# A change to a kernel

A Trainium2 kernel in Tile. Each change is traced through the code before it is run; then its result is given, and at the end why.

## The inputs

From the reference program:

~~~python
D_MODEL = 1024
BATCH = 1
SEQ = 256
DEPTH = 2
DEC_BATCH = 8
DEC_SEQ = 4
PAST_LEN = 2048
PAGE_SIZE = 128
N_MIXERS = 2
N_GDN_LAYERS = (DEPTH + 1) // 2
N_SSM_LAYERS = DEPTH // 2
CONV_WIDTH = 4
EPS = 1e-6
GDN_QK_HEADS = 8
GDN_V_HEADS = 16
GDN_HEAD_DIM = 128
GDN_QK_DIM = GDN_QK_HEADS * GDN_HEAD_DIM
GDN_V_DIM = GDN_V_HEADS * GDN_HEAD_DIM
GDN_CONV_DIM = 2 * GDN_QK_DIM + GDN_V_DIM
GDN_PROJ = GDN_CONV_DIM + GDN_V_DIM + 2 * GDN_V_HEADS
GDN_CHUNK = 64
SSM_D_INNER = 2 * D_MODEL
SSM_HEAD_DIM = 64
SSM_HEADS = SSM_D_INNER // SSM_HEAD_DIM
SSM_GROUPS = 4
SSM_STATE = 128
SSM_CONV_DIM = SSM_D_INNER + 2 * SSM_GROUPS * SSM_STATE
SSM_PROJ = SSM_D_INNER + SSM_CONV_DIM + SSM_HEADS
SSM_CHUNK = 64
FFN_HIDDEN = ((-(-8 * D_MODEL // 3) + 255) // 256) * 256
kernel_name = "hybrid_gdn_ssd_adaln_decode_step"
~~~

The reference program's inputs, by name, type and shape:

~~~text
x_prompt: float32 [1, 256, 1024]
x_sample: float32 [8, 4, 1024]
c_prompt: float32 [1, 1024]
c_sample: float32 [8, 1024]
state_gdn: float32 [1, 8, 16, 128, 128]
state_gdn_conv: float32 [1, 8, 3, 4096]
state_ssm: float32 [1, 8, 32, 64, 128]
state_ssm_conv: float32 [1, 8, 3, 3072]
w_mod: float32 [2, 1024, 6144]
b_mod: float32 [2, 6144]
norm_mix: float32 [2, 1024]
norm_ffn: float32 [2, 1024]
norm_final: float32 [1024]
gdn_w_in: float32 [1, 1024, 6176]
gdn_conv_w: float32 [1, 4, 4096]
gdn_a_log: float32 [1, 16]
gdn_dt_bias: float32 [1, 16]
gdn_norm: float32 [1, 128]
gdn_w_out: float32 [1, 2048, 1024]
ssm_w_in: float32 [1, 1024, 5152]
ssm_conv_w: float32 [1, 4, 3072]
ssm_conv_b: float32 [1, 3072]
ssm_a_log: float32 [1, 32]
ssm_dt_bias: float32 [1, 32]
ssm_d: float32 [1, 32]
ssm_norm: float32 [1, 2048]
ssm_w_out: float32 [1, 2048, 1024]
ffn_w_gate_up: float32 [2, 1024, 5632]
ffn_w_down: float32 [2, 2816, 1024]
~~~

## The kernel

This version passes the check below. Parts that the changes do not touch are left out, as marked.

~~~python
from contextlib import ExitStack, contextmanager
import concourse.bass as bass
import concourse.tile as tile
from concourse import mybir
from concourse._compat import with_exitstack
F32 = mybir.dt.float32
F32R = mybir.dt.float32r
I32 = mybir.dt.int32
AF = mybir.ActivationFunctionType
ALU = mybir.AluOpType
ADD, SUB, MUL, MIN, MAX = ALU.add, ALU.subtract, ALU.mult, ALU.min, ALU.max
P = 128
NP_ = 256
NS = 32
NT = NP_ + NS
NB = 8
DM = 1024
KD = DM // P
# ... lines 19 to 22 left out
def tile_hybrid_step(ctx: ExitStack, tc: tile.TileContext, I, O):
    nc = tc.nc
    V, S, G, T, SY = nc.vector, nc.scalar, nc.gpsimd, nc.tensor, nc.sync
    const = ctx.enter_context(tc.tile_pool(name="const", bufs=1))
    wp = ctx.enter_context(tc.tile_pool(name="wp", bufs=1))
    psd = ctx.enter_context(tc.tile_pool(name="psd", bufs=3, space=bass.MemoryType.PSUM))
    psm = ctx.enter_context(tc.tile_pool(name="psm", bufs=2, space=bass.MemoryType.PSUM))
    half = []
    pss = ctx.enter_context(tc.tile_pool(name="pss", bufs=1, space=bass.MemoryType.PSUM))
    dram = ctx.enter_context(tc.tile_pool(name="dram", bufs=1, space=bass.MemoryType.DRAM))
    def pm(shape, name, tag="f"):
        if tag == "m" and half:
            if len(half) == 1:
                half.append(psm.tile([P, 512], F32, tag="m", name=name))
                t = half[1][:, 0:256]
            else:
                t = half.pop()[:, 256:512]
        else:
            t = psm.tile([P, 512], F32, tag=tag, name=name)
        n = 1
        for s in shape[1:]:
            n *= s
        v = t[:shape[0], :n]
        if len(shape) == 3:
            v = v.rearrange("p (a b) -> p a b", a=shape[1])
        elif len(shape) == 4:
            v = v.rearrange("p (a b c) -> p a b c", a=shape[1], b=shape[2])
        return v
    def mm(out, lhsT, rhs, start=True, stop=True):
        return T.matmul(out, lhsT=lhsT, rhs=rhs, start=start, stop=stop)
    def burst(calls):
        first = calls[0]()
        with tc.issue_after(first.ins), tc.high_priority(offset=4000):
            for c in calls[1:]:
                c()
    def stt(out, a, s, b, o0, o1):
        return V.scalar_tensor_tensor(out=out, in0=a, scalar=s, in1=b, op0=o0, op1=o1)
    def tt(out, a, b, op):
        V.tensor_tensor(out=out, in0=a, in1=b, op=op)
    def ts(out, a, s1, s2, o0, o1=ALU.bypass):
        V.tensor_scalar(out=out, in0=a, scalar1=s1, scalar2=s2, op0=o0, op1=o1)
# ... lines 64 to 68 left out
    def cp(out, a):
        S.activation(out=out, in_=a, func=AF.Copy)
    ident = const.tile([P, P], F32, name="ident")
# ... lines 72 to 81 left out
    G.memset(ident, 0.0)
    sel(ident, [[-1, P]], 0, 1, ALU.not_equal, 1.0)
    csT = const.tile([P, KD, 32], F32, name="csT")
# ... lines 85 to 94 left out
    for m, b0, c0, c1 in ((mS[:, 0, :], -1, 1, -1), (mS[:, 1, :], 0, 1, -1), (lstS[:, :], -1, -1, 1)):
        mv = m.rearrange("p (b t) -> p b t", t=4)
        sel(m, [[c0, P]], b0, c1)
# ... lines 98 to 105 left out
    x = const.tile([P, KD, NT], F32, name="x")
    hh = const.tile([P, KD, NT], F32R, name="hh")
    hl = const.tile([P, KD, NT], F32R, name="hl")
# ... lines 109 to 118 left out
        return wp.tile([P, 1024], F32, tag="raw", name=name, bufs=6)
    def sqt(name):
        return wp.tile([P, NT], F32, tag="sq", name=name, bufs=3)
    spare = []
    def mod_steps(l, s, m):
        pmod = pss.tile([P, 256], F32, tag="s", name=f"mod{l}{s}")
        rs_ = []
        for k in range(KD):
            r = spare.pop(0)() if spare else raw_tile(f"wm{l}{s}{k}")
            SY.dma_start(r, I["w_mod"][l, k * P:(k + 1) * P, s * DM:(s + 1) * DM])
            rs_.append(r)
            if k % 2:
                burst([lambda q=q, k=k, r=r_: mm(pmod[32 * q:32 * q + 32, :], csT[:, k, :], r[:, 256 * q:256 * q + 256],
                                                 start=(k == 1), stop=(k == KD - 2))
# ... lines 133 to 139 left out
        for h in range(2):
            T.transpose(pt[:, h, :], mt[:, h * P:(h + 1) * P], ident)
        tt(m.rearrange("p (q h) r -> p h q r", h=2),
           pt.rearrange("p h (q r) -> p h q r", q=4)[:, :, :, 0:9],
           bmodT[:, l, s, :].rearrange("p (q h) -> p h q", h=2).unsqueeze(3).to_broadcast([P, 2, 4, 9]), ADD)
        if s in (1, 4):
            nw = nmix(l) if s == 1 else nffn(l)
            stt(m, m, 1.0, nw.unsqueeze(2).to_broadcast([P, KD, 9]), ADD, MUL)
        yield
    mod = {(l, s): const.tile([P, KD, 9], F32, name=f"modT{l}{s}") for l in range(2) for s in range(6)}
    todo = []
    def queue_mods(l, ss_):
        for s in ss_:
            todo.append(mod_steps(l, s, mod[l, s]))
    done = [0]
    def fill(n=1):
        while n > 0 and todo:
# ... lines 157 to 160 left out
            except StopIteration:
                todo.pop(0)
# ... lines 163 to 166 left out
    class Norm:
        def add(self, k):
# ... lines 169 to 174 left out
            if k < KD - 1:
# ... lines 176 to 187 left out
        def apply(self, A, B, u=None, W=None, c0=0, at=()):
            r = None if u is not None else self.rstd()
            t = sqt("hs")[:, 0:256].rearrange("p (k t) -> p k t", k=KD)
            t4 = t.rearrange("p k (b t) -> p k b t", t=4)
            xs = (x if u is None else u)[:, :, NP_:NT].rearrange("p k (b t) -> p k b t", t=4)
            bc = lambda a: a[:, :, 1:9].unsqueeze(3).to_broadcast([P, KD, NB, 4])
            tt(t4, xs, bc(A), MUL)
            if u is None:
                tt(t, t, r[:, NP_:NT].unsqueeze(1).to_broadcast([P, KD, NS]), MUL)
            tt(t4, t4, bc(B), ADD)
            cp(hh[:, :, NP_:NT], t)
            tt(hl[:, :, NP_:NT], t, hh[:, :, NP_:NT].bitcast(F32), SUB)
            for k in range(KD):
                for i, a_ in enumerate(at):
                    if a_ == k:
                        load_early(W, c0, 4 * i, 4)
                if u is None:
                    v = sqt("hu")[:, 0:NP_]
                    stt(v, x[:, k, 0:NP_], A[:, k, 0:1], r[:, 0:NP_], MUL, MUL)
                    h = act(hh[:, k, 0:NP_], v, AF.Identity, bias=B[:, k, 0:1])
                    last = stt(hl[:, k, 0:NP_], v, B[:, k, 0:1], hh[:, k, 0:NP_].bitcast(F32), ADD, SUB)
                else:
                    v = u[:, k, 0:NP_]
                    ts(v, v, A[:, k, 0:1], B[:, k, 0:1], MUL, ADD)
                    cp(hh[:, k, 0:NP_], v)
                    tt(hl[:, k, 0:NP_], v, hh[:, k, 0:NP_].bitcast(F32), SUB)
# ... lines 214 to 220 left out
    def residual(k, ps, gt):
        stt(x[:, k, 0:NP_], ps[:, 0:NP_], gt[:, k, 0:1], x[:, k, 0:NP_], MUL, ADD)
        u = wp.tile([P, NS], F32, tag="ru", name="ru", bufs=2)
        tt(u.rearrange("p (b t) -> p b t", t=4), ps[:, NP_:NT].rearrange("p (b t) -> p b t", t=4),
           gt[:, k, 1:9].unsqueeze(2).to_broadcast([P, NB, 4]), MUL)
        tt(x[:, k, NP_:NT], x[:, k, NP_:NT], u, ADD)
    def chunk_load(W, c0, k0, nk, off=100):
        r = raw_tile("rw")
        n = nk * 256
        SY.dma_start(r[:, :n].rearrange("p (k c) -> p k c", c=256),
                     W[k0 * P:(k0 + nk) * P, c0:c0 + 256].rearrange("(k p) c -> p k c", p=P))
        wh = wp.tile([P, 1024], F32R, tag="wh", name="wh", bufs=4)
        wl = wp.tile([P, 1024], F32R, tag="wl", name="wl", bufs=2)
        with tc.high_priority(offset=off):
# ... lines 235 to 238 left out
    def load_early(W, c0, k0, nk):
        early[c0, k0] = chunk_load(W, c0, k0, nk, 0)
    def dense_chunk(ps, W, c0, k0, nk, kr, xh, xl):
        wh, wl = early.pop((c0, k0), None) or chunk_load(W, c0, k0, nk)
# ... lines 243 to 248 left out
                mm(ps[m], wh[:, o:o + P], xl[:, kk, :], start=False, stop=(kk == kr[1] - 1))
            yield
    def dense_g(ps, W, c0, nK, xh, xl):
        ps.extend(psd.tile([P, NT], F32, tag="d", name="pd") for _ in range(2))
        for k0 in range(0, nK, 4):
            yield from dense_chunk(ps, W, c0, k0, min(4, nK - k0), (0, nK), xh, xl)
    def dense(W, c0, nK, xh, xl):
        ps = []
# ... lines 257 to 262 stand in the diff
        done = [0] * len(work)
        for i in range(1, top + 1):
            for w, (g, n, off) in enumerate(work):
                while done[w] * top < i * n:
                    done[w] += 1
                    if off:
                        with tc.high_priority(offset=off):
                            next(g, None)
                    else:
                        next(g, None)
        for g, _, off in work:
            for _ in g:
                pass
    def mix(a, na, b, nb):
        j = 0
        for i in range(na):
            next(a, None)
            yield
            while (j + 1) * na <= (i + 1) * nb:
# ... lines 282 to 284 left out
        yield from a
        yield from b
    def take(g, n):
        for _ in range(n):
            next(g, None)
            yield
    def urgent(g, off):
        while True:
# ... lines 293 to 298 left out
    def mods(n):
        for _ in range(n):
            fill(1)
            yield
    def chain_gens(*gens):
        for g in gens:
            yield from g
    def plan(text, kinds):
        gens, n = [], 0
        for w in text.split():
            make, steps = kinds[w[0]]
            gens.append(make(int(w[1:])))
            n += steps or int(w[1:])
        return chain_gens(*gens), n
    def load32(W, c0):
        r = raw_tile("rw32")
        rv = r[:, :KD * 32].rearrange("p (k c) -> p k c", c=32)
        SY.dma_start(rv, W[:, c0:c0 + 32].rearrange("(k p) c -> p k c", p=P))
# ... lines 317 to 325 left out
    def dense32(W, c0, xh, xl):
        ps = psd.tile([P, NT], F32, tag="d", name="pd")
        whv, wlv = early.pop((c0, 32), None) or load32(W, c0)
        for k in range(KD):
            mm(ps, whv[:, k, :], xh[:, k, :], start=(k == 0), stop=False)
            mm(ps, wlv[:, k, :], xh[:, k, :], start=False, stop=False)
            mm(ps, whv[:, k, :], xl[:, k, :], start=False, stop=(k == KD - 1))
# ... lines 333 to 350 left out
    def softplus(sp, y, n, nm):
# ... lines 352 to 359 left out
        V.reciprocal(out=q, in_=q)
# ... lines 361 to 375 left out
    class Conv:
# ... lines 377 to 381 left out
        def flush(self):
            if self.late is not None:
                g, o = self.late
                self.late = None
                po = pm([P, P], "po")
                T.transpose(po, o.rearrange("p k y -> p (k y)"), ident)
                ot = hcs[2 + g % 2]
                cp(ot, po)
                for k in range(4):
                    c0 = g * 512 + k * P
                    SY.dma_start(self.out_p[:, c0:c0 + P], ot[32 * k:32 * k + 3])
                    SY.dma_start(self.out_s[:, :, c0:c0 + P].rearrange("b s c -> (b s) c"), ot[32 * k + 3:32 * k + 27])
        def group(self, g):
            sp = self.sp
            ht = hcs[g % 2]
            for k in range(4):
                c0 = g * 512 + k * P
                SY.dma_start(ht[32 * k:32 * k + 24], self.hist_src[:, :, c0:c0 + P].rearrange("b s c -> (b s) c"))
            ph = pm([P, P], "ph")
            T.transpose(ph, ht, ident)
            h = sp.tile([P, 4, 24], F32, tag="hist", name="hist", bufs=2)
            cp(h, ph.rearrange("p (k y) -> p k y", y=32)[:, :, 0:24])
            o = sp.tile([P, 4, 32], F32, tag="cvo", name="cvo", bufs=2)
            G.memset(o[:, :, 27:32], 0.0)
            self.live[g] = [h, o, 0]
        def block(self, ps, c):
# ... lines 408 to 432 left out
            self.flush()
# ... lines 434 to 454 left out
    def out_proj(W, parts, nK, xh, xl, gt, nrm):
        for k0s in parts:
            ks = range(k0s[0], k0s[1], 4)
            wide = 2 if k0s[1] < nK and len(parts) == 2 and k0s[1] == 12 else 1
            for p0 in range(0, 4, wide):
                pairs = range(p0, p0 + wide)
                ps = {p_: [psd.tile([P, NT], F32, tag="d", name="pd"),
                           pm([P, NT], "pd4", "m") if p_ % 2 and not half else psd.tile([P, NT], F32, tag="d", name="pd")]
                      for p_ in pairs}
                for k0 in ks:
                    for p_ in pairs:
                        for m, _ in enumerate(dense_chunk(ps[p_], W, 256 * p_, k0, min(4, k0s[1] - k0), k0s, xh, xl)):
                            if k0 == ks[-1]:
                                with tc.high_priority(offset=100 if nrm is final[0] else 0):
                                    residual(2 * p_ + m, ps[p_][m], gt)
                                if k0s[1] == nK:
                                    nrm.add(2 * p_ + m)
                            yield
    def gdn(gt1, nrm):
        W = I["gdn_w_in"][0]
        gst = ExitStack()
        half.append(0)
        gp = gst.enter_context(tc.tile_pool(name="gp", bufs=1))
        sp = gst.enter_context(tc.tile_pool(name="gsp", bufs=2))
# ... lines 479 to 490 left out
        pba = dense32(W, 6144, hh, hl)
        ba = p0.tile([32, 384], F32, name="ba")
        cp(ba[:, 0:NP_], pba[0:32, 0:NP_])
        cp(ba[:, NP_:384].rearrange("p (q t) -> p q t", q=4),
           pba[0:32, NP_:NT].unsqueeze(1).to_broadcast([32, 4, NS]))
        pb = pm([P, 3, 32], "pb", "m")
        for i in range(3):
            T.transpose(pb[:, i, :], ba[:, i * P:(i + 1) * P], ident[:32, :32])
        gb = gp.tile([P, 3, 32], F32, name="gb")
        ts(gb[:, :, 0:16], pb[:, :, 0:16], -1.0, None, MUL)
        tt(gb[:, :, 16:32], pb[:, :, 16:32], dtb.unsqueeze(1).to_broadcast([P, 3, 16]), ADD)
# ... lines 502 to 505 left out
        tt(g, gb[:, :, 16:32], nea.unsqueeze(1).to_broadcast([P, 3, 16]), MUL)
# ... lines 507 to 509 left out
        for q in range(4):
            s = slice(32 * q, 32 * q + 32)
            for d, src in ((gA, g[s, 2, :]), (bA, beta[s, 2, :]), (nA, gb[s, 2, 0:16])):
                V.tensor_copy(d[s].rearrange("p (r e) -> p r e", r=2),
# ... lines 514 to 532 left out
        for c in range(2):
            T.transpose(pcx[:, c, :], cumT[:, c * P:(c + 1) * P], ident[:16, :16])
        T.transpose(pcx[:, 2, 0:4], cumST, ident[:4, :4])
        mm(pcx[:, 2, 8:12], lstS, gA)
        cum = gp.tile([P, 2, 16], F32, name="cum")
        V.tensor_copy(cum, pcx[:, 0:2, :])
# ... lines 539 to 541 left out
        V.tensor_copy(cumA, pcx[:, 2, 0:4])
# ... lines 543 to 560 left out
        kqt = [pjt(F32, f"kq{j}") for j in range(8)]
        kq = lambda c, j, x: kqt[j][:, (2 * c + x) * P:(2 * c + x + 1) * P]
# ... lines 563 to 580 left out
            mh = gp.tile([P, 1], F32, name=f"mh{h}")
            act(junk, perm[h], AF.Copy, accum=mh)
            ts(em[:, h, :], ec[:, 1, 16:20], mh, None, MUL)
        vsr = gp.tile([P, 4, 4, NS], F32, name="vsr")
        zsm = gp.tile([P, 2, 2, 4, NS], F32, name="zsm")
        cv = Conv(sp, cwg, I["state_gdn_conv"][0], 32, O[3][0, 0], O[7][0], False)
        def sumsq(x, o, src):
            act(junk, src, AF.Square, accum=ss[:, x, o:o + 1])
        zss, vts = {}, {}
# ... lines 590 to 596 stand in the diff
            zss[j] = zs
# ... lines 598 to 630 stand in the diff
                for x_ in range(2):
                    o = 512 * h + 16 * (h if x_ == 0 else 1 - h)
                    G.tensor_copy(
                        km[:, o:o + 528].rearrange("p (b y) -> p b y", y=132)[:, :, 0:128].rearrange(
                            "p b (q t) -> p b q t", q=4)[:, :, :, 0:4],
                        kqs[:, r, x_, :, 16 * h:16 * h + 16].rearrange("p q (b t) -> p b q t", t=4))
            pa = pss.tile([P, 2, 256], F32, tag="s", name="spa")
            ss_ = []
            for b in range(NB):
                s0 = raw_tile("s0")
                SY.dma_start(s0.rearrange("p (h v) -> p h v", h=8),
                             I["state_gdn"][0, b, 8 * r:8 * r + 8].rearrange("h k v -> k h v"))
                ss_.append(s0)
                if b % 2:
                    burst([lambda q=q, b=b_: mm(pa[32 * q:32 * q + 32, b // 4, :], km[:, b * P + 32 * q:b * P + 32 * q + 32],
                                                ss_[b][:, 256 * q:256 * q + 256], start=(b == 1), stop=(b == NB - 2))
                           for b_ in (b, b - 1) for q in range(4)])
                yield
            cp(KSQ[:, r].rearrange("p x e v -> p x (e v)"), pa)
        with tc.tile_pool(name="gp1", bufs=1) as p1:
            big = lambda tag, name, n=1024: p1.tile([P, n], F32, tag=tag, name=name)
            v32 = lambda a: a.rearrange("p (n i) -> p n i", i=32)
            Kt = [big(f"kt{c}", "Kt", 1056)[:, 0:1024].rearrange("p (h k) -> p h k", h=8) for c in range(2)]
# ... lines 654 to 658 left out
            def decay_steps():
                nbv = nb.rearrange("p c h -> p (c h)")
                for h in range(2):
                    ns = slice(16 * h, 16 * h + 16)
                    tt(D[:, ns], D[:, ns], nbv[:, ns].unsqueeze(2).to_broadcast([P, 16, 32]), ADD)
                    yield
                    ts(D[:, ns], D[:, ns], 0.0, None, MIN)
                    act(D[:, ns], D[:, ns], AF.Exp)
                    yield
                act(elS, cbs.rearrange("p i (q b t) -> p i q b t", q=4, t=4)[:, :, :, :, 3], AF.Exp)
                for i in range(4):
                    ts(cbs[:, i, :], cbs[:, i, :], nA[:, i:i + 1], 0.0, ADD, MIN)
                    if i % 2:
                        yield
                act(cbs, cbs, AF.Exp)
# ... lines 674 to 698 stand in the diff
                sumsq(0, 16 + r, pk[:, r, :])
            cp(KA, pk)
            ts(ss[:, 0], ss[:, 0], EPS, None, ADD)
            newton_rsqrt(gp, rs, ss[:, 0, :], 18, "n18")
            for c in range(2):
                tt(Kt[c], Kt[c], rs[:, 8 * c:8 * c + 8].unsqueeze(2).to_broadcast([P, 8, P]), MUL)
                for jg in range(2):
                    pk = pm([P, 4, P], "pkb")
                    for i in range(4):
                        T.transpose(pk[:, i, :], Kt[c][:, 4 * jg + i, :], ident)
                    for i in range(4):
                        cp(kq(c, 4 * jg + i, 0), pk[:, i, :])
            tt(KA, KA, rs[:, 16:18].unsqueeze(2).to_broadcast([P, 2, P]), MUL)
            pk = pm([P, 2, P], "pkc")
            for r in range(2):
                T.transpose(pk[:, r, :], KA[:, r, :], ident)
            cp(kqs[:, :, 0].rearrange("p r q t -> p r (q t)"), pk)
            Gd = p1.tile([P, 16, 32], F32, name="Gd")
            for c in range(2):
                for jg in range(2):
                    pg = pm([P, 4, P], "pg")
                    for i in range(4):
                        k_ = kq(c, 4 * jg + i, 0)
                        mm(pg[:, i, :], k_, k_)
                    for b in range(4):
                        s = slice(32 * b, 32 * b + 32)
                        o = 8 * c + 4 * jg
                        tt(Gd[s, o:o + 4, :], pg[s, :, s], strict32[s].unsqueeze(1).to_broadcast([32, 4, 32]), MUL)
# ... lines 727 to 730 left out
            V.transpose(out=Lt, in_=D.rearrange("p n i -> p i n"))
# ... lines 732 to 734 left out
            for jj in range(31):
                n, w = 31 - jj, jj + 1
                tm = p1.tile([P, 256], F32, tag="ftm", name="ftm")
                tv = tm[:, 0:n * w].rearrange("p (i c) -> p i c", c=w)
                tt(tv, Lt[:, jj + 1:32, jj:jj + 1].to_broadcast([P, n, w]),
                   X[:, jj:jj + 1, 0:w].to_broadcast([P, n, w]), MUL)
                tt(X[:, jj + 1:32, 0:w], X[:, jj + 1:32, 0:w], tv, SUB)
            V.transpose(out=Ydc.rearrange("p n i -> p i n"), in_=X)
            V.transpose(out=Ync.rearrange("p n i -> p i n"), in_=X.rearrange("p i c -> p c i"))
            kms = [big(f"kt{r}", f"kms{r}", 1056) for r in range(2)]
# ... lines 745 to 751 stand in the diff
            sumsq(1, 16 + r, pk[:, r, :])
        ts(ss[:, 1], ss[:, 1], EPS, None, ADD)
        newton_rsqrt(gp, rq, ss[:, 1, :], 18, "n18")
        ts(rq, rq, 128.0 ** -0.5, None, MUL)
        tt(rq2, rq, rq, MUL)
        p2 = gst.enter_context(tc.tile_pool(name="gp2", bufs=2))
        ogt = {}
        def c1(n):
# ... lines 760 to 775 left out
        def pre(j):
# ... lines 777 to 780 left out
            PP, U, Kd = pps.pop(j), fac("U"), fac("Kd")
# ... lines 782 to 786 left out
            for c in range(2):
                pk = pm([P, 2, P], "pkk", "f")
                mm(pk, kq(c, j, 0), kqt[j][:, 2 * c * P:(2 * c + 2) * P])
                yield
                GM = p2.tile([P, 2, P], F32, tag="GM", name="GM", bufs=1)
                tt(GM, pk, mKQ, MUL)
                NN = p2.tile([P, 2, P], F32, tag="NN", name="NN", bufs=1)
                gx = lambda x: GM[:, x:x + 1, :].to_broadcast([P, 2, P])
# ... lines 795 to 797 left out
                T.transpose(pt, kq(c, j, 0), ident)
# ... lines 799 to 817 left out
        def scan(j):
            vt, zs = vts.pop(j), zss.pop(j)
            PP, U, Kd = pres.pop(j)
            hs_ = lambda a, c, e: a[:, c, 2 * j + e:2 * j + e + 1]
            oss = p2.tile([P, 2, 2], F32, tag="oss", name="oss")
            o = vt
            two = lambda n, l, v: apply_n([l[:, 0, :], l[:, 1, :]], v, "m")
            for c in range(2):
                if c == 1:
                    pq = pm([P, 2, P], "pkq", "m")
                    mm(pq, kq(1, j, 0), S1)
                    yield
                    for e in range(2):
                        stt(vt[:, 1, e, :], pq[:, e, :], hs_(ec, 1, e), vt[:, 1, e, :], MUL, ADD)
                p = two("pe", U[:, c], vt[:, c])
# ... lines 833 to 840 left out
                else:
# ... lines 842 to 845 left out
                    mm(pq2, kq(1, j, 1), S1)
                    yield
                    qo = p2.tile([P, 2, P], F32, tag="qo", name="qo", bufs=1)
                    for e in range(2):
                        act(qo[:, e, :], pq2[:, e, :], AF.Copy, scale=hs_(ec, 0, e))
# ... lines 851 to 863 left out
            rsel = lambda a: a[:, j:16:8].unsqueeze(2).to_broadcast([P, 2, 2])
# ... lines 865 to 873 left out
            for c in range(2):
                pO = pm([P, 2, P], "pO", "m")
                for e in range(2):
                    T.transpose(pO[:, e, :], o[:, c, e, :], ident)
# ... lines 878 to 887 left out
        def sample(r):
            pk = pm([P, 2, P], "spk")
            mm(pk, kqs[:, r, 0].rearrange("p q t -> p (q t)"), kqs[:, r].rearrange("p x q t -> p (x q t)"))
            yield
            GM = p2.tile([P, 2, P], F32, tag="GM", name="GMs", bufs=1)
            tt(GM, pk, mS, MUL)
            cb = cbs[:, 2 * r:2 * r + 2, :]
            NN = p2.tile([P, 2, P], F32, tag="NN", name="NNs", bufs=1)
            gx = lambda x: GM[:, x:x + 1, :].to_broadcast([P, 2, P])
            tt(NN, cb, gx(0), MUL)
            tt(cb, cb, gx(1), MUL)
            pv_ = pm([P, 2, P], "spv")
            for e in range(2):
                T.transpose(pv_[:, e, :], vsr[:, 2 * r + e].rearrange("p q t -> p (q t)"), ident)
# ... lines 902 to 904 left out
            cp(Vs, pv_)
# ... lines 906 to 936 left out
            newton_rsqrt(p2, rr, oss, 2, "n2")
            ts(rr, rr, rq[:, 16 + r:17 + r], None, MUL)
            pO = pm([P, 2, P], "spO")
            for e in range(2):
                ts(qo[:, e, :], qo[:, e, :], rr[:, e:e + 1], None, MUL)
                T.transpose(pO[:, e, :], qo[:, e, :], ident)
# ... lines 943 to 953 left out
        def seq(*g):
            return chain_gens(*g)
        class OV:
            def __init__(self, i):
                self.i = i
            def __getitem__(self, k):
                return ogt[k[1] // 2][self.i][:, k[1] % 2, :]
        proj = out_proj(I["gdn_w_out"][0], ((0, 8), (8, 16)), 16, OV(0), OV(1), gt1, nrm)
        run = lambda g: [None for _ in g]
        load_pp(0)
        load_pp(1)
        run(pre(0))
# ... lines 966 to 972 stand in the diff
                ("v7 z6 m1 o004", 1),
                ("z7 p4 m1 s1", 0),
                ("m4 p5", 3),
                ("p1 o102 m3 p6 m1 o123", -1))):
            fl, n = plan(line, fk)
            weave((scan(j), 14), (pre(j + 1) if j < 7 else None, 13), (fl, n + more))
        cv.flush()
        run(sample_out(1, range(3, 4)))
        ensure(3)
# ... lines 982 to 989 left out
    def ffn(l, gt2, prev, nrm, late, n_late, n_mods):
# ... lines 991 to 994 left out
        W, WD = I["ffn_w_gate_up"][l], I["ffn_w_down"][l]
        def main():
            for p_ in range(KF // 2):
                pg, pu, gs = [], [], []
                yield from dense_g(pg, W, p_ * 256, KD, hh, hl)
                for m in range(2):
                    t = fp.tile([P, NT], F32, tag="gs", name="gs", bufs=4)
                    act(t, pg[m], AF.Silu)
                    gs.append(t)
                yield from dense_g(pu, W, FFN + p_ * 256, KD, hh, hl)
                for m in range(2):
                    k = 2 * p_ + m
# ... lines 1007 to 1010 left out
            yield from out_proj(WD, ((0, KF),), KF, ah, al, gt2, nrm)
# ... lines 1012 to 1016 left out
        weave((main(), 136), (work, n_late), (mods(n_mods[1]), n_mods[1] + n_mods[2]) if n_mods[1] > 0 else (None, 0))
# ... lines 1018 to 1025 left out
    def pattern(lp, src, outs, coefs, n, nm, vw=None):
# ... lines 1027 to 1030 left out
        for i, (o, (c_, m_)) in enumerate(zip(outs, coefs)):
# ... lines 1032 to 1035 left out
    def late_gdn(fst):
        lp = fst.enter_context(tc.tile_pool(name="lateg", bufs=1))
        lps.append(lp)
# ... lines 1039 to 1053 left out
        for r in range(2):
            G.tensor_copy(kB[:, 4 * r:4 * r + 4, :].rearrange("p j (b s t) -> p (j b) s t", s=4, t=4),
                          kqs[:, r, 0].rearrange("p q (b t) -> p (q b) t", t=4).unsqueeze(2).to_broadcast([P, 32, 4, 4]))
        KB = [lp.tile([P, 8 * P], F32R, name=f"KB{v}") for v in range(2)]
        for h2 in range(2):
            pk = pm([P, 4, P], "lk")
            for i in range(4):
                T.transpose(pk[:, i, :], kB[:, 4 * h2 + i, :], ident)
            pattern(lp, pk.rearrange("p a b -> p (a b)"), [KB[v][:, 512 * h2:512 * h2 + 512] for v in range(2)],
# ... lines 1063 to 1091 left out
    def ssm(gt1, nrm):
        W = I["ssm_w_in"][0]
        gst = ExitStack()
        gp = gst.enter_context(tc.tile_pool(name="sp0", bufs=1))
# ... lines 1096 to 1105 left out
        BC = gp.tile([P, 8, NP_], F32, name="BC")
        Bt = gp.tile([P, 2, 4, P], F32, name="Bt")
# ... lines 1108 to 1117 left out
        sp = gst.enter_context(tc.tile_pool(name="sp1", bufs=2))
# ... lines 1119 to 1123 left out
        def decays():
            pdt = dense32(W, 5120, hh, hl)
            room = [sp.tile([P, 2, 384], F32, tag="sD", name="dec", bufs=3).rearrange("p e t -> p (e t)")
                    for _ in range(2)]
# ... lines 1128 to 1130 left out
                def tile(shape, dtype=F32, tag=None, name=None):
                    i = 0 if at_[0] + shape[1] <= 768 else 1
                    o = at_[i]
                    at_[i] += shape[1]
                    return room[i][0:shape[0], o:o + shape[1]]
            dtT = Carve.tile([32, 512])
            cp(dtT[:, 0:NP_], pdt[0:32, 0:NP_])
            cp(dtT[:, 256:384].rearrange("p (q t) -> p q t", q=4),
               pdt[0:32, NP_:NT].unsqueeze(1).to_broadcast([32, 4, NS]))
            cp(dtT[:, 384:512].rearrange("p (b s t) -> p b s t", s=4, t=4),
               pdt[0:32, NP_:NT].rearrange("p (b t) -> p b t", t=4).unsqueeze(2).to_broadcast([32, NB, 4, 4]))
            yield
            ptd = pm([P, 4, 32], "ptd", "m")
            for i in range(4):
                T.transpose(ptd[:, i, :], dtT[:, i * P:(i + 1) * P], ident[:32, :32])
            tt(dt, ptd, dtb.unsqueeze(1).to_broadcast([P, 4, 32]), ADD)
            softplus(Carve, f2(dt), 128, "ss")
            tt(la, dt, neaS.unsqueeze(1).to_broadcast([P, 4, 32]), MUL)
            for q in range(4):
                s = slice(32 * q, 32 * q + 32)
                V.tensor_copy(laA[s], la[s, 2, 8 * q:8 * q + 8])
                V.tensor_copy(dtA[s], dt[s, 2, 8 * q:8 * q + 8])
# ... lines 1153 to 1172 left out
            for c in range(2):
                T.transpose(pcx[:, c, :], cumT[:, c * P:(c + 1) * P], ident[:32, :32])
            T.transpose(pcx[:, 2, 0:8], cumST, ident[:8, :8])
            mm(pcx[:, 3, :], lstS, la[:, 3, :])
            V.tensor_copy(cum, pcx[:, 0:2, :])
            V.tensor_copy(cumA, pcx[:, 2, 0:8])
# ... lines 1179 to 1190 left out
        def group_rstd(pn, n):
            u = sp.tile([P, 2], F32, tag="gru", name="gru")[:, :n]
            r = sp.tile([P, 2], F32, tag="grr", name="grr")[:, :n]
            ts(u, pn[:, 0:n], 0.25 / 512, EPS, MUL, ADD)
            newton_rsqrt(sp, r, u, n, f"gr{n}")
            d = sqt("dg")[:, 0:n * P]
            for c in range(n):
                ts(d[:, c * P:(c + 1) * P], ident, r[:, c:c + 1], None, MUL)
            mm(pn[:, 256:256 + n * P], ones, d)
            return pn[:, 256:256 + n * P]
# ... lines 1201 to 1218 stand in the diff
            if h2 == 0:
                xfs[g] = sp.tile([P, 4, NP_], F32, tag="xf", name="xf")
# ... lines 1221 to 1245 stand in the diff
            zfs[g, h2] = zf
            yield
        def prep(g):
            for pp in range(4):
                D = sp.tile([P, 2, 384], F32, tag="sD", name="D", bufs=3)
                h0 = 8 * g + 2 * pp
                SY.dma_start(D[:, :, 0:NP_], cumd[h0:h0 + 2, :].partition_broadcast(P))
                for e in range(2):
                    h, d = h0 + e, D[:, e, :]
# ... lines 1255 to 1260 left out
        def core(g, pt="m"):
            xf, xt = xfs.pop(g), xts.pop(g)
            CBm = epA.rearrange("p r e t -> p (r e) t")[:, 0:3, :]
            pcb = pm([P, 3, P], "pcb", pt)
            mm(f2(pcb[:, 0:2, :]), BC[:, g, 0:P], BC[:, 4 + g, :])
            mm(pcb[:, 2, :], BC[:, g, P:NP_], BC[:, 4 + g, P:NP_])
            yield
            tt(CBm[:, 0:3:2, :], pcb[:, 0:3:2, :], triU.unsqueeze(1).to_broadcast([P, 2, P]), MUL)
            V.tensor_copy(CBm[:, 1, :], pcb[:, 1, :])
            for pp in range(4):
                D = Ds.pop((g, pp))
                tt(D, D, f2(CBm).unsqueeze(1).to_broadcast([P, 2, 384]), MUL)
                py = pm([P, NP_], "py", pt)
                ev = lambda e: slice(64 * e, 64 * e + 64)
                burst([lambda e=e: mm(py[ev(e), :], xt[:, 0, pp, ev(e)], D[:, e, 0:256], stop=False) for e in range(2)] +
                      [lambda e=e: mm(py[ev(e), P:], xt[:, 1, pp, ev(e)], D[:, e, 256:384], start=False) for e in range(2)])
                yield
                blk = 4 * g + pp
                stt(xf[:, pp, :], xf[:, pp, :], Dp[:, blk:blk + 1], py, MUL, ADD)
                tt(xf[:, pp, :], xf[:, pp, :], zfs[g, pp // 2][:, pp % 2, :], MUL)
                if pp == 0:
                    sq = sp.tile([P, NP_], F32, tag="sqa", name="sqa", bufs=1)
                    act(sq, xf[:, pp, :], AF.Square)
                else:
                    s1 = sqt("ssq")[:, 0:NP_]
                    act(s1, xf[:, pp, :], AF.Square)
# ... lines 1287 to 1291 left out
            xv = xt.rearrange("p c k (e y) -> p c (k e) y", e=2)
            for c in range(2):
                tt(xv[:, c], xv[:, c], te[:, c, 8 * g:8 * g + 8].unsqueeze(2).to_broadcast([P, 8, 64]), MUL)
            r = group_rstd(pn, 2)
            pst = pm([P, 4, P], "pst", pt)
            for pp in range(4):
                for c in range(2):
                    mm(pst[:, pp, :], xt[:, c, pp, :], Bt[:, c, g, :], start=(c == 0), stop=(c == 1))
# ... lines 1300 to 1303 left out
            for pp in range(4):
                blk = 4 * g + pp
                stt(xf[:, pp, :], xf[:, pp, :], nwssm[:, blk:blk + 1], r, MUL, MUL)
                cp(yh[:, blk, 0:NP_], xf[:, pp, :])
                tt(yl[:, blk, 0:NP_], xf[:, pp, :], yh[:, blk, 0:NP_].bitcast(F32), SUB)
                yield
        pyo = []
        def s0_products():
            kms = sp.tile([P, 1024], F32, tag="skms", name="skms", bufs=1)
            G.memset(kms, 0.0)
            masked_blocks(kms, BCs[:, 1])
            pyo.append(pss.tile([P, 512], F32, tag="s", name="pyo"))
            for b in range(NB):
                hs = []
                for h2 in range(2):
                    h0 = raw_tile("h0")
                    SY.dma_start(h0.rearrange("p (k n) -> p k n", k=8),
                                 I["state_ssm"][0, b, 16 * h2:16 * h2 + 16].rearrange("(k e) p n -> (e p) k n", e=2))
                    for gi in range(2):
                        s = slice(512 * gi, 512 * gi + 512)
                        pt = pm([P, 4, P], "pht")
                        for k in range(4):
                            o = (4 * gi + k) * P
                            T.transpose(pt[:, k, :], h0[:, o:o + P], ident)
                        cp(h0[:, s], f2(pt))
                        hs.append(h0[:, s])
                        yield
                burst([lambda g=g: mm(pyo[0][32 * g:32 * g + 32, :], kms[:, b * P + 32 * g:b * P + 32 * g + 32], hs[g],
                                      start=(b == 0), stop=(b == NB - 1)) for g in (3, 0, 1, 2)])
                yield
        kg = lambda a: a.rearrange("p (g k) -> p k g", k=4).unsqueeze(3).to_broadcast([P, 4, 4, NS])
        scb_ = []
        def sample_decays():
            cbs = sp.tile([P, 1024], F32, tag="skms", name="scbs", bufs=1).rearrange("p (i t) -> p i t", i=8)
            scb_.append(cbs)
# ... lines 1339 to 1353 left out
            tt(yA.rearrange("p (h y) -> p h y", h=8), pyo[0].rearrange("p (h y) -> p h y", h=8),
               ecA.unsqueeze(2).to_broadcast([P, 8, 64]), MUL)
            scb_.append(yA)
            yield
        def sample():
            cbs, yA = scb_
            pxa = pm([P, 4, P], "pxa")
            for pp in range(4):
                T.transpose(pxa[:, pp, :], f2(xsA[:, pp]), ident)
# ... lines 1363 to 1371 left out
            for pp in range(4):
                T.transpose(pyT[:, pp, :], yA[:, pp * P:(pp + 1) * P], ident)
# ... lines 1374 to 1382 left out
            for g0, g1 in ((0, 3), (3, 4)):
# ... lines 1384 to 1392 left out
                tt(y1k[:, :, cs], y1k[:, :, cs], r[:, cs].unsqueeze(1).to_broadcast([P, 4, 32 * (g1 - g0)]), MUL)
# ... lines 1394 to 1396 left out
        s0 = s0_products()
        seq = chain_gens
        fill(1)
        weave((decays(), 6), (seq(*[bc_pair(p_) for p_ in range(4)]), 29), (mods(4), 18))
        smp_ = urgent(sample(), 300)
        proj = out_proj(I["ssm_w_out"][0], ((0, 12), (12, 16)), 16, yh, yl, gt1, nrm)
        kinds = dict(x=(lambda n: x_pair(n // 10, n % 10), 7), z=(lambda n: z_pair(n // 10, n % 10), 5), m=(mods, 0),
# ... lines 1404 to 1406 left out
        for g, (line, more, side, smore, nc_, np_, tag) in enumerate((
                ("z01 z00 x00 x01", 3, "m4", 8, 0, 8, "m"),
# ... lines 1409 to 1414 left out
            weave((core(g - 1, tag) if g else None, nc_), (main, n + more),
                  (prep(g) if g < 4 else None, np_), (side if m else None, m + smore))
        cv.flush()
        for _ in proj:
# ... lines 1419 to 1423 left out
        hold(nrm, [lambda: f2(sp.tile([P, 4, NP_], F32, tag="xf", name="wmx"))] * 2 +
             [lambda: flat(sp.tile([P, 2, 4, P], F32, tag="xt", name="wmt"))] * 2)
        gst.close()
    def late_ssm(fst):
        lp = fst.enter_context(tc.tile_pool(name="lates", bufs=1))
        bB = late_tile(lp, "bB")[:, 0:512].bitcast(F32).rearrange("p (j x) -> p j x", j=4)
        G.tensor_copy(bB.rearrange("p j (b s t) -> p (j b) s t", s=4, t=4),
                      BCs[:, 0].rearrange("p q (b t) -> p (q b) t", t=4).unsqueeze(2).to_broadcast([P, 32, 4, 4]))
        pk = pm([P, 4, P], "lb")
        for i in range(4):
            T.transpose(pk[:, i, :], bB[:, i, :], ident)
        BB = lp.tile([P, 4, 2, P], F32R, name="BB")
        pattern(lp, pk.rearrange("p a b -> p (a b)"), [BB[:, :, v, :] for v in range(2)],
# ... lines 1437 to 1439 left out
        for g in range(4):
# ... lines 1441 to 1445 left out
            px = pm([P, 8, 64], "lx")
            for k in range(4):
                T.transpose(px[:, 2 * k:2 * k + 2, :].rearrange("p a b -> p (a b)"), xB[:, k, :], ident)
            xw = xt_[:, 512:1024].rearrange("p (k y) -> p k y", k=8)
            tt(xw, px, dtwB[:, 8 * g:8 * g + 8].unsqueeze(2).to_broadcast([P, 8, 64]), MUL)
            pattern(lp, xw.rearrange("p a b -> p (a b)"), [XB[:, g, :]], [(cD, pat[:, 1:2])], 512, "lx")
        yield
        for bq in range(4):
            for h2 in range(2):
                hv, Bz = [], []
                for g in (2 * h2, 2 * h2 + 1):
                    t = lp.tile([P, 2 * P], F32R, tag="Bz", name="Bz", bufs=3)
                    act(t, BB[:, g].rearrange("p v n -> p (v n)").bitcast(F32), AF.Copy, scale=mB[:, bq:bq + 1])
                    Bz.append(t)
                for v in range(2):
                    t = late_tile(lp, "h0u").bitcast(F32).rearrange("p (k n) -> p k n", k=8)
                    SY.dma_start(t, I["state_ssm"][0, 2 * bq + v, 16 * h2:16 * h2 + 16].rearrange(
                        "(k e) p n -> (e p) k n", e=2))
                    hv.append(t)
                for k2 in range(4):
                    pu = pm([P, 2, 2, P], "lsu")
                    for i in range(2):
                        k = 2 * k2 + i
                        g, pp = 2 * h2 + k // 4, k % 4
                        mm(pu[:, i].rearrange("p v n -> p (v n)"), XB[:, g, pp * P:(pp + 1) * P], Bz[k // 4])
                    for i in range(2):
                        k = 2 * k2 + i
                        g, pp = 2 * h2 + k // 4, k % 4
# ... lines 1474 to 1477 left out
                for v in range(2):
                    SY.dma_start(O[8][0, 2 * bq + v, 16 * h2:16 * h2 + 16].rearrange("(k e) p n -> (e p) k n", e=2), hv[v])
# ... lines 1480 to 1482 left out
    with tc.tile_pool(name="boot", bufs=1) as bp:
# ... lines 1484 to 1487 left out
        pc = pm([P, KD, 32], "pc")
        for k in range(KD):
            T.transpose(pc[:, k, 0:9], cin[:, k * P:(k + 1) * P], ident[:9, :9])
# ... lines 1491 to 1497 left out
        for i, n in enumerate((P, P, NS)):
            t = bp.tile([P, DM], F32, name=f"xt{i}")
            src = I["x_prompt"][0, i * P:(i + 1) * P, :] if i < 2 else I["x_sample"].rearrange("b t d -> (b t) d")
            SY.dma_start(t[:n], src)
            for g in range(2):
                px = pm([P, 4, P], "px")
                for k in range(4):
                    T.transpose(px[:, k, :n], t[:n, (4 * g + k) * P:(4 * g + k + 1) * P], ident[:n, :n])
                V.tensor_copy(x[:, 4 * g:4 * g + 4, i * P:i * P + n], px[:, :, :n])
# ... lines 1507 to 1509 left out
        T.transpose(pv[:, 0, :], vr[0], ident)
        V.tensor_copy(vT[0], pv[:, 0, :])
        fill(4)
        for k in range(KD):
            nrm.add(k)
        r = nrm.rstd()
        xr = bp.tile([P, KD, NT], F32, name="xr")
        for k in range(KD):
# ... lines 1518 to 1525 left out
        for i, n in ((1, P), (2, P), (3, 17)):
            T.transpose(pv[:, i, :n], vr[i][:n], ident[:n, :n])
            V.tensor_copy(vT[i][:, :n], pv[:, i, :n])
# ... lines 1529 to 1547 left out
    with tc.tile_pool(name="boot2", bufs=1) as bp:
        pr = bp.tile([P, 3, P], F32, name="pr")
        G.memset(pr, 0.0)
        for i, w in enumerate((8, 4, 16)):
            G.memset(pr[:, i, :].rearrange("p (a h w) -> p a h w", h=2, w=w)[:, :, 1, :], 1.0)
        pp_ = pm([P, 3, P], "ppat")
        for i in range(3):
            T.transpose(pp_[:, i, :], pr[:, i, :], ident)
        V.tensor_copy(pat, pp_[:, :, 0])
# ... lines 1557 to 1560 left out
        V.tensor_copy(pv2[:, 1:2], pat[:, 2:3])
# ... lines 1562 to 1578 left out
    class Final:
# ... lines 1580 to 1586 left out
        def add(self, k):
# ... lines 1588 to 1591 left out
            for i, n in enumerate((P, P, NS)):
                p_ = pm([P, 256], "fa", "m" if i == 2 else "f")
                for m in range(k + 1 - k0):
                    T.transpose(p_[:n, m * P:(m + 1) * P], x[:, k0 + m, i * P:i * P + n], ident)
                act(sqt("fjunk")[:n, 0:w], p_[:n, 0:w], AF.Square, scale=DM ** -0.5, accum=self.ss[:n, i, c:c + 1])
                tt(self.y[i][:n, k0 * P:k0 * P + w], p_[:n, 0:w], self.w[:n, k0 * P:k0 * P + w], MUL)
        def finish(self):
            a = fin.tile([P, 3], F32, name="fa")
            r = fin.tile([P, 3], F32, name="fr")
            V.tensor_reduce(out=a, in_=self.ss, op=ADD, axis=mybir.AxisListType.X)
            newton_rsqrt(fin, r, a, 3, "nf")
            for i, n in enumerate((P, P, NS)):
                dst = O[0][0, i * P:(i + 1) * P, :] if i < 2 else O[1].rearrange("b t d -> (b t) d")
                for h, s in enumerate((slice(0, 512), slice(512, DM)) if i < 2 else (slice(0, DM),)):
# ... lines 1606 to 1621 left out
def kernel(**inputs):
# ... lines 1623 to 1625 left out
    from concourse import mybir as _mybir
    from concourse.bass_utils import run_bass_kernel_spmd as _run
    nc = _bacc.Bacc("TRN2", target_bir_lowering=False, num_devices=1)
    arrays, I, O = {}, {}, []
    for name in _INS:
        a = _np.ascontiguousarray(inputs[name])
        arrays[f"in_{name}_dram"] = a
        I[name] = nc.dram_tensor(f"in_{name}_dram", a.shape, _mybir.dt.from_np(a.dtype), kind="ExternalInput").ap()
    for i, shape in enumerate(_OUTS):
        O.append(nc.dram_tensor(f"out_{i}_dram", shape, _mybir.dt.float32, kind="ExternalOutput").ap())
# ... lines 1636 to 1639 left out
~~~

## The check

Each version is built for the chip and then run in the instruction-level simulator with its race detector on. The run must end, and the outputs must be finite and agree with the reference within bounds. A version can fail by a data race, a semaphore race, a deadlock, NaN or inf, wrong values, a read of memory that it has not written, or a refusal by the build. The simulator fills memory that was never written with NaN and refuses most reads of bytes that still belong to an earlier tile. Tile gives a tile its slot at its first write; tiles of one tag take their slots in the order in which the code first writes them, while other ready work may be reordered; a deadlock over slots is found when the kernel is built.

## Change 1, to the kernel above

~~~diff
--- before.py
+++ after.py
@@ -257,6 +257,15 @@
         for _ in dense_g(ps, W, c0, nK, xh, xl):
             pass
         return ps
+    pend = []
+    def flush():
+        while pend:
+            pend.pop(0)()
+    def dense_f(ps, W, c0):
+        for i, _ in enumerate(dense_g(ps, W, c0, KD, hh, hl)):
+            if i == 0:
+                flush()
+            yield
     def weave(*work):
         work = [(w[0], w[1], w[2] if len(w) > 2 else 0) for w in work if w[0] is not None]
         top = max(n for _, n, _ in work)
@@ -590,7 +599,7 @@
         def z_pair(j):
             r, q = j // 4, j % 4
             ps = []
-            yield from dense_g(ps, W, 4096 + j * 256, KD, hh, hl)
+            yield from dense_f(ps, W, 4096 + j * 256)
             zs = sp.tile([P, 2, 256], F32, tag="zs", name="zs", bufs=4)
             for e in range(2):
                 gate(ps[e], zs[:, e, :], zsm[:, r, e, q, :])
@@ -598,33 +607,38 @@
             yield
         def q_pair(p_):
             ps = []
-            yield from dense_g(ps, W, p_ * 256, KD, hh, hl)
-            pk = pm([P, 2, 2, P], "pqt")
+            yield from dense_f(ps, W, p_ * 256)
             for m in range(2):
                 j = 2 * p_ + m
                 cv.silu(cv.block(ps[m], j), kqt[j][:, 0:512].rearrange("p (c y) -> p c y", y=P)[:, 1:4:2, :],
                           kqs[:, j // 4, 1, j % 4, :], split=True)
-                for c in range(2):
-                    T.transpose(pk[:, c, m, :], kq(c, j, 1), ident)
-            for m in range(2):
-                for c in range(2):
-                    sumsq(1, 8 * c + 2 * p_ + m, pk[:, c, m, :])
+            def squares():
+                pk = pm([P, 2, 2, P], "pqt")
+                for m in range(2):
+                    for c in range(2):
+                        T.transpose(pk[:, c, m, :], kq(c, 2 * p_ + m, 1), ident)
+                for m in range(2):
+                    for c in range(2):
+                        sumsq(1, 8 * c + 2 * p_ + m, pk[:, c, m, :])
+            pend.append(squares)
             yield
         def v_pair(j):
             r, q = j // 4, j % 4
             ps = []
-            yield from dense_g(ps, W, 2048 + j * 256, KD, hh, hl)
+            yield from dense_f(ps, W, 2048 + j * 256)
             vf = []
             for e in range(2):
                 vf.append(sp.tile([P, 256], F32, tag="kf", name="vf"))
                 cv.silu(cv.block(ps[e], 16 + 2 * j + e), vf[e], vsr[:, 2 * r + e, q, :])
                 yield
-            pv_ = pm([P, 2, 2, P], "pvt")
-            for e in range(2):
-                for c in range(2):
-                    T.transpose(pv_[:, c, e, :], vf[e][:, c * P:(c + 1) * P], ident)
-            vts[j] = sp.tile([P, 2, 2, P], F32, tag="vt", name="vt", bufs=3)
-            cp(vts[j], pv_)
+            def turn():
+                pv_ = pm([P, 2, 2, P], "pvt")
+                for e in range(2):
+                    for c in range(2):
+                        T.transpose(pv_[:, c, e, :], vf[e][:, c * P:(c + 1) * P], ident)
+                vts[j] = sp.tile([P, 2, 2, P], F32, tag="vt", name="vt", bufs=3)
+                cp(vts[j], pv_)
+            pend.append(turn)
             yield
         def s0_products(r, km):
             for h in range(2):
@@ -674,25 +688,28 @@
                 yield
             def k_pair(p_):
                 ps = []
-                yield from dense_g(ps, W, 1024 + p_ * 256, KD, hh, hl)
+                yield from dense_f(ps, W, 1024 + p_ * 256)
                 kf = []
                 for m in range(2):
                     j = 2 * p_ + m
                     kf.append(sp.tile([P, 256], F32, tag="kf", name="kf"))
                     cv.silu(cv.block(ps[m], 8 + j), kf[m], ksr[:, j, :])
                     yield
-                pk = pm([P, 2, 2, P], "pkt")
-                for m in range(2):
+                def turn():
+                    pk = pm([P, 2, 2, P], "pkt")
+                    for m in range(2):
+                        for c in range(2):
+                            T.transpose(pk[:, c, m, :], kf[m][:, c * P:(c + 1) * P], ident)
+                    for m in range(2):
+                        for c in range(2):
+                            sumsq(0, 8 * c + 2 * p_ + m, pk[:, c, m, :])
                     for c in range(2):
-                        T.transpose(pk[:, c, m, :], kf[m][:, c * P:(c + 1) * P], ident)
-                for m in range(2):
-                    for c in range(2):
-                        sumsq(0, 8 * c + 2 * p_ + m, pk[:, c, m, :])
-                for c in range(2):
-                    cp(Kt[c][:, 2 * p_:2 * p_ + 2, :], pk[:, c])
+                        cp(Kt[c][:, 2 * p_:2 * p_ + 2, :], pk[:, c])
+                pend.append(turn)
                 yield
             w1, n1 = plan("k0 q0 k1 k3 q1 k2 q2 q3", dict(k=(k_pair, 7), q=(q_pair, 5), z=(z_pair, 5), v=(v_pair, 7)))
             weave((w1, n1 + 1), (mods(8), 12), (decay_steps(), 9))
+            flush()
             pk = pm([P, 2, P], "pks")
             for r in range(2):
                 T.transpose(pk[:, r, :], ksr[:, 4 * r:4 * r + 4, :].rearrange("p q t -> p (q t)"), ident)
@@ -745,7 +762,7 @@
             for t in kms:
                 G.memset(t, 0.0)
             w2, n2 = plan("z3 z0 z1 z2 v0 v1", dict(z=(z_pair, 5), v=(v_pair, 7)))
-            weave((w2, n2), (chain_gens(s0_products(0, kms[0]), s0_products(1, kms[1])), 16))
+            weave((w2, n2), (chain_gens(s0_products(0, kms[0]), s0_products(1, kms[1])), 16), (mods(4), 6))
         pk = pm([P, 2, P], "pqs")
         for r in range(2):
             T.transpose(pk[:, r, :], kqs[:, r, 1].rearrange("p q t -> p (q t)"), ident)
@@ -966,7 +983,7 @@
         fk = dict(v=(v_pair, 7), z=(z_pair, 5), m=(mods, 0), s=(sample, 9), p=(lambda n: take(proj, n), 0),
                   o=(lambda n: sample_out(n // 100, range(n // 10 % 10, n % 10)), 1))
         for j, (line, more) in enumerate((
-                ("v2 m4 v3", 3),
+                ("v2 v3", 3),
                 ("v4 m1 m3 z4", 6),
                 ("m4 s0 v5", -2),
                 ("m2 z5 v6", -1),
@@ -1201,18 +1218,20 @@
         cv = Conv(sp, cws, I["state_ssm_conv"][0], 24, O[5][0, 0], O[9][0], True)
         def bc_pair(p_):
             ps = []
-            yield from dense_g(ps, W, 4096 + p_ * 256, KD, hh, hl)
+            yield from dense_f(ps, W, 4096 + p_ * 256)
             for m in range(2):
                 k = 2 * p_ + m
                 at = cv.block(ps[m], 16 + k)
                 cv.silu(at, BC[:, k, :], BCs[:, k // 4, k % 4, :])
                 yield
             if p_ < 2:
-                pb = pm([P, 2, 2, P], "pbt")
-                for m in range(2):
-                    for c in range(2):
-                        T.transpose(pb[:, c, m, :], BC[:, 2 * p_ + m, c * P:(c + 1) * P], ident)
-                V.tensor_copy(Bt[:, :, 2 * p_:2 * p_ + 2, :], pb)
+                def turn():
+                    pb = pm([P, 2, 2, P], "pbt")
+                    for m in range(2):
+                        for c in range(2):
+                            T.transpose(pb[:, c, m, :], BC[:, 2 * p_ + m, c * P:(c + 1) * P], ident)
+                    V.tensor_copy(Bt[:, :, 2 * p_:2 * p_ + 2, :], pb)
+                pend.append(turn)
                 yield
         xfs, zfs, xts, Ds = {}, {}, {}, {}
         def x_pair(g, h2):
@@ -1221,25 +1240,27 @@
                 xts[g] = sp.tile([P, 2, 4, P], F32, tag="xt", name="xt")
             xf, xt = xfs[g], xts[g]
             ps = []
-            yield from dense_g(ps, W, 2048 + (4 * g + 2 * h2) * P, KD, hh, hl)
+            yield from dense_f(ps, W, 2048 + (4 * g + 2 * h2) * P)
             for m in range(2):
                 pp = 2 * h2 + m
                 at = cv.block(ps[m], 4 * g + pp)
                 cv.silu(at, xf[:, pp, :], xsA[:, pp, g, :])
                 yield
-            px = pm([P, 2, 2, P], "pxt")
-            for m in range(2):
+            def turn():
+                px = pm([P, 2, 2, P], "pxt")
+                for m in range(2):
+                    for c in range(2):
+                        T.transpose(px[:, c, m, :], xf[:, 2 * h2 + m, c * P:(c + 1) * P], ident)
+                hs_ = 8 * g + 4 * h2
                 for c in range(2):
-                    T.transpose(px[:, c, m, :], xf[:, 2 * h2 + m, c * P:(c + 1) * P], ident)
-            hs_ = 8 * g + 4 * h2
-            for c in range(2):
-                tt(xt[:, c, 2 * h2:2 * h2 + 2, :].rearrange("p k (e y) -> p (k e) y", e=2),
-                   px[:, c].rearrange("p k (e y) -> p (k e) y", e=2),
-                   dt[:, c, hs_:hs_ + 4].unsqueeze(2).to_broadcast([P, 4, 64]), MUL)
+                    tt(xt[:, c, 2 * h2:2 * h2 + 2, :].rearrange("p k (e y) -> p (k e) y", e=2),
+                       px[:, c].rearrange("p k (e y) -> p (k e) y", e=2),
+                       dt[:, c, hs_:hs_ + 4].unsqueeze(2).to_broadcast([P, 4, 64]), MUL)
+            pend.append(turn)
             yield
         def z_pair(g, h2):
             ps = []
-            yield from dense_g(ps, W, (4 * g + 2 * h2) * P, KD, hh, hl)
+            yield from dense_f(ps, W, (4 * g + 2 * h2) * P)
             zf = sp.tile([P, 2, NP_], F32, tag="zf", name="zf", bufs=4)
             for m in range(2):
                 gate(ps[m], zf[:, m, :], zsA[:, 2 * h2 + m, g, :])
~~~

### Trace

1. Hunks in order.
- - `pend`, `flush`, `dense_f`: a list of deferred closures, run after the first step of the next dense group.
- gdn `z_pair`, `q_pair`, `v_pair`, `k_pair`: `dense_f` replaces `dense_g`. The transposes, squares and copies move into closures, touching PSUM tag "f" and SBUF tags "kf" and "vt".
- After w1: an explicit `flush()`.
- w2 weave: adds `(mods(4), 6)`, which touches PSUM tag "s" (`pss`, bufs=1) and tag "raw" (bufs=6).
- Scan line 0: "v2 m4 v3" becomes "v2 v3".
- ssm `bc_pair`, `x_pair`, `z_pair`: the same deferral, with `Bt` and `xt` written in closures.

2. Do the closures capture the right names? `p_`, `j`, `vf`, `kf`, `h2` and `xt` are locals of one generator call, and each call makes its own closure. No later pair rebinds them. `squares` writes `2 * p_ + m` out in place of `j`, the same index. Closed.

3. Tag "kf" in pool gsp has two slots. v0 fills both, and its turn still has to read them. v1's `dense_f` calls `flush()` at i == 0, before v1 reaches `vf.append(sp.tile(...))`. The reads are therefore traced before the next pair's first write. Closed by `if i == 0: flush()`.

4. Is `vts[j]` present at `vts.pop(j)`? w2 ends with v1, whose turn stays pending. v0's turn ran inside v1, so `scan(0)` finds its entry. In line 0, v2 flushes v1 and v3 flushes v2. In line 1, v4 flushes v3 and z4 flushes v4. z5 flushes v5 at j=3; v7 flushes v6 and z6 flushes v7 at j=4. Every entry exists before its scan.
The "vt" tag has three slots. v3's turn now comes in line 1, after scan(0); v4 waits for scan(1) and v7 for scan(4). Those scans already hold their inputs, so these waits end.

5. k and q: the order is "k0 q0 k1 k3 q1 k2 q2 q3". Each closure runs in the next pair, and q3's runs at the new `flush()`, before `ts(ss[:, 0], ...)` and `newton_rsqrt`. `Kt` is complete by then. Closed.

6. The added `(mods(4), 6)` beside `s0_products`. Both sides use the only slot of tag "s": `pmod = pss.tile([P, 256], F32, tag="s", ...)` and `pa = pss.tile([P, 2, 256], F32, tag="s", name="spa")`. Both draw loads from `raw_tile`, six slots. The question is whether one can hold "s" while the other holds every raw slot.
Weave counts: n2 = 4*5 + 2*7 = 34, s0 has 16 and mods has 6, so top = 34. The test `done[w] * top < i * n` fires s0 step n at the first i above 2.125n: i = 1, 3, 5, 7, 9, 11, 13, 15, then 18. Mods fire at i = 1, 6, 12, 18. Within one i the order is w2, s0, mods.

7. What one mods step covers: the tail of the k loop is left out, including its yield. The printed `if k % 2: burst(...)` suggests one step per pair of k, so four steps per mod; the deleted "m4" fits that. Taking it so:
- i=1: s0 traces the load of b=0 with no write of `pa`, since the burst is under `if b % 2`. Then mods load wm0 and wm1, and the burst writes `pmod`. `pmod` is the first of the two to write "s".
- i=3: b=1 loads, and its burst is the first write of `pa`. It must wait for `pmod` to be released.
- i=5: b=2. i=6: wm2, wm3 and their burst. i=7, 9, 11: b=3, b=4, b=5.
- i=12: wm4, wm5. i=13, 15: b=6, b=7. i=18: wm6, wm7 and the reading of `pmod`.

8. Raw slots on that order. wm0 to wm3 are consumed by bursts into `pmod`, which owns its bank, so they free. Dense chunks are split into wh/wl and free. The s0 tiles b=0 to b=5 are read only by matmuls into `pa`, so none frees. They are six tiles against `bufs=6`. The next raw tiles in code order, dense chunks and wm4 among them, find no slot.
`pmod` cannot end without wm4 to wm7. `pa` cannot begin without `pmod` ending. b=0 to b=5 cannot free without `pa`. The cycle closes.

9. Can anything break it? `high_priority` in `burst` reorders ready work only; tiles of one tag are still first written in code order. `r = spare.pop(0)() if spare else raw_tile(...)` would avoid raw slots if `spare` held tiles. The printed `hold(...)` that supplies such tiles comes at the end of ssm; any other filling is in left-out lines.
If instead a step covered a single k, `pa` for r=0 would write first, at i=3. The four steps would then leave `pmod` half filled after i=18, ahead of `pa` for r=1 (first write after i=18). That second `pa` would wait for a mod finished only in line 1, after all eight of its s0 loads, and jam the raw tag likewise. The finding does not hang on that detail.
Without the change s0 had "s" alone in w2, and the mod ran in line 0, where nothing else writes "s".

10. ssm deferral, briefly. x01's turn is pending when the next weave starts with `core(0)`. Core's first step writes only `pcb`, and its pp=2 and pp=3 reads of `xt` come some steps later, after a main line beginning with a dense pair would flush. The later lines are left out, so whether x31's turn is flushed before `core(3)` cannot be read here. `Bt` from bc1 is flushed by bc2's `dense_f`. New operands are the old ones: TensorE into PSUM, ScalarE or VectorE out of it.

11. Weighing: the deferral traces clean where its lines are printed. The w2 addition gives a cycle between the single "s" slot and the six "raw" slots, by code order and hence on every schedule. The build's slot allocation meets it before any value exists. The forecast is a deadlock; the residual doubt is the omitted mod step lines and the state of `spare`.

Verdict before the run: it deadlocks (chance of passing: 10 in 100).

### Result

The version deadlocked.

~~~text
DeadlockException: Deadlock detected!
Tile rw_1921 (needed by I-1922, InstDMACopy from kernel.py::230) is waiting for a slot of tag 'raw' of pool 'wp' (bufs=6); all of that tag's slots are held by s0_1756, s0_1801, s0_1832, s0_1868, s0_1908, wm032_1854.
Tile spa_1755 (needed by I-1803, InstMatmult from kernel.py::52) is waiting for a slot of tag 's' of pool 'pss' (bufs=1); all of that tag's slots are held by mod03_1758.
Tile cvo_2938 (needed by I-2939, InstMemset from kernel.py::414) is waiting for a slot of tag 'cvo' (without tag= or offset=, a tile's tag is its name) of pool 'gsp' (bufs=2); all of that tag's slots are held by cvo_2196, cvo_2589.
If the tiles on a line above must be live at the same time, raise bufs= for their tag or give some of them another tag.
  line 1657, in kernel: with _tile.TileContext(nc) as tc:
~~~

## Trying a fix

Step 8 holds the cycle: spa_1755 waits for the one "s" slot of mod03_1758, while five s0 tiles and wm032_1854 hold the six "raw" slots before rw_1921. One repair is to keep mod03 closed whenever `pa` opens; four steps may leave it half filled, so for that they belong after both products.

~~~diff
--- before.py
+++ after.py
@@ -763,5 +763,5 @@
                 G.memset(t, 0.0)
             w2, n2 = plan("z3 z0 z1 z2 v0 v1", dict(z=(z_pair, 5), v=(v_pair, 7)))
-            weave((w2, n2), (chain_gens(s0_products(0, kms[0]), s0_products(1, kms[1])), 16), (mods(4), 6))
+            weave((w2, n2), (chain_gens(s0_products(0, kms[0]), s0_products(1, kms[1]), mods(4)), 20))
         pk = pm([P, 2, P], "pqs")
         for r in range(2):
~~~

Both `pa` tiles are written and copied out before mod03 takes "s", so their s0 tiles free. Sixteen product steps and four mod steps make 20. A half-filled mod03 may stay open until line 1, as line 0's m4 left it before; one raw tile may wait with it. The larger risk is hidden: x31's deferred turn may come too late for `core(3)`, on left-out lines. A pass is likelier. Chance of passing: 77 in 100.

The patched version passed the check.

The pass bears out the order "both products, then mods"; it does not test the weave count of 20, which only spaces the steps. It does not show how many steps one mod takes; "four steps may leave it half filled" was a guess at left-out lines. The feared late turn of x31 did not make the check fail. The patch cures the cycle and keeps the mods in w2, but gives up their overlap with the two products. The patched version was not run on a chip.

## Why change 1 failed

The deciding rule comes from the check above: tiles of one tag are first written in code order, and a deadlock over slots is found at build. With one slot for tag "s", a user of it must be able to end without anything queued behind the other user. Before the change w2 drew no mods, so `s0_products` met no second user of "s" there. The next mod steps came in line 0, after the code had copied out both `pa` tiles.

On a chip. The build stops while the instructions are being ordered, so no program exists and nothing reaches a chip.

The trace in hindsight. The forecast was right; the question of step 6 and the cycle of step 8 decided it. Step 8 has false details: "wm0 to wm3 are consumed ... so they free", but the message shows wm032 still holding a slot. "They are six tiles" should be five s0 tiles (b=0 to b=4) plus wm032, so the tag filled before b=5.

Step 7's guess of one step per pair, four per mod, rested on left-out lines, and the message speaks against it. wm032_1854 belongs to i=6, but only 13 ids lie between it and s0_1868. After its own load they would leave two for the dense step of i=7 if wm033's tile, load and eight matmuls were there as well. So that step likely loaded wm032 alone, with wm033 and the freeing burst due only at i=12.

A mod then likely takes eight steps, the first covering k=0 and k=1. The mod entries of step 7's list from i=6 on and step 9's "the mod ran in line 0" are then likely false: four steps ran there and four more ("m1 m3") in line 1. Step 9's other case, one k per step, was nearer, but mod03 still wrote "s" first. Its doubt about `spare` is settled enough: wm032 came from "raw". Step 10's doubt about the last `x_pair` turn rested on left-out lines; the patched version keeps those lines and passed.

To carry over. When a weave gains a second generator that takes slots of the same scarce tag, list the first writes in code order. Count which tiles of a shared load tag each user must hold until it gets its slot, and which it still needs before it can release that slot.
